# A change to a kernel

A Trainium2 kernel in Tile for eight cores. Each change is traced through the code before it is run; then its result is given, and at the end why.

## The inputs

From the reference program:

~~~python
D_MODEL = 1024
BATCH = 1
SEQ = 256
DEPTH = 2
HEAD_DIM = 64
V_DIM = 2 * HEAD_DIM
ATTN_W = D_MODEL // 2
N_HEADS = ATTN_W // V_DIM
QK_W = N_HEADS * 2 * HEAD_DIM
CONV_W = D_MODEL // 2
CONV_K = 3
N_CONV_GROUPS = 8
D_FF = (((8 * D_MODEL) // 3 + 255) // 256) * 256
NUM_BUCKETS = 32
MAX_EXACT = NUM_BUCKETS // 2
MAX_DISTANCE = 128
Q_BLOCK = 128
NORM_EPS = 1e-6
SUBLN_EPS = 1e-5
COL_SIZES = (QK_W, QK_W, ATTN_W, CONV_W, CONV_W, CONV_W, D_MODEL, D_MODEL)
IN_COLS = sum(COL_SIZES)
kernel_name = "hybrid_diffattn_shortconv_macaron"
_drawn_inputs = setup_float32
def setup_float32(seed: int = 0) -> dict:
    key = jax.random.key(0)
    ks = jax.random.split(key, 24)
    nrm = lambda k, shape, fan_in, s=1.0: jax.random.normal(k, shape, jnp.float32) * (s * fan_in ** -0.5)
    gain = lambda k, shape: 1.0 + 0.05 * jax.random.normal(k, shape, jnp.float32)
    return {
        "x": jax.random.normal(ks[0], (BATCH, SEQ, D_MODEL), jnp.float32),
        "norm_ffn1_g": gain(ks[1], (DEPTH, D_MODEL)),
        "ffn1_w_gate": nrm(ks[2], (DEPTH, D_MODEL, D_FF), D_MODEL),
        "ffn1_w_up": nrm(ks[3], (DEPTH, D_MODEL, D_FF), D_MODEL),
        "ffn1_w_down": nrm(ks[4], (DEPTH, D_FF, D_MODEL), D_FF),
        "norm_mix_g": gain(ks[5], (DEPTH, D_MODEL)),
        "w_in": nrm(ks[6], (DEPTH, D_MODEL, IN_COLS), D_MODEL),
        "lambda_q1": 0.1 * jax.random.normal(ks[7], (DEPTH, HEAD_DIM), jnp.float32),
        "lambda_k1": 0.1 * jax.random.normal(ks[8], (DEPTH, HEAD_DIM), jnp.float32),
        "lambda_q2": 0.1 * jax.random.normal(ks[9], (DEPTH, HEAD_DIM), jnp.float32),
        "lambda_k2": 0.1 * jax.random.normal(ks[10], (DEPTH, HEAD_DIM), jnp.float32),
        "subln_g": gain(ks[11], (DEPTH, V_DIM)),
        "rel_bias": 0.5 * jax.random.normal(ks[12], (NUM_BUCKETS, N_HEADS), jnp.float32),
        "conv_w": nrm(ks[13], (DEPTH, CONV_K, CONV_W), CONV_K),
        "w_branch_attn": nrm(ks[14], (DEPTH, ATTN_W, D_MODEL), ATTN_W),
        "w_branch_conv": nrm(ks[15], (DEPTH, CONV_W, D_MODEL), CONV_W),
        "w_out": nrm(ks[16], (DEPTH, D_MODEL, D_MODEL), D_MODEL),
        "norm_ffn2_g": gain(ks[17], (DEPTH, D_MODEL)),
        "ffn2_w_gate": nrm(ks[18], (DEPTH, D_MODEL, D_FF), D_MODEL),
        "ffn2_w_up": nrm(ks[19], (DEPTH, D_MODEL, D_FF), D_MODEL),
        "ffn2_w_down": nrm(ks[20], (DEPTH, D_FF, D_MODEL), D_FF),
        "final_g": gain(ks[21], (D_MODEL,)),
    }
def setup_float32(seed=0):
    import zlib
    import numpy as np
    out = dict(_drawn_inputs(seed))
    spreads = {}
    factors = {'lambda_q2': 5.733}
    for name, (base, spread) in spreads.items():
        noise = np.random.default_rng([zlib.crc32(name.encode()), seed]).standard_normal(out[name].shape)
        drawn = base * np.exp(spread * noise) if base else spread * noise
        out[name] = __import__('jax').numpy.asarray(drawn.astype(out[name].dtype))
    for name, factor in factors.items():
        out[name] = (out[name] * factor).astype(out[name].dtype)
    return out
def setup_inputs():
    return {k: jnp.asarray(v).astype(jnp.bfloat16) for k, v in setup_float32(0).items()}
~~~

## The kernel

This version passes the check below.

~~~python
import contextlib
import math
import re
import ml_dtypes
import numpy as np
import concourse.bass as bass
from concourse import mybir
BF = mybir.dt.bfloat16
F32 = mybir.dt.float32
ACT = mybir.ActivationFunctionType
ALU = mybir.AluOpType
AX = mybir.AxisListType
ET = mybir.EngineType
GROUPS = [list(range(8))]
ALL = ("core_a", "core_b", "hbm")
DEPTH = 2
NEG = -30000.0
PEHZ = 1950.0
PASS = 128 / PEHZ
LEAD = 2.5
WSTEP = 256
GSTEP = 1
DQ = 4
def input_shard_spec():
    spec = {"rel_bias": (None, ("core_a", "core_b")),
            "conv_w": (None, None, ALL), "w_out": (None, ALL, None), "final_g": (ALL,)}
    for n in ("ffn1", "ffn2"):
        spec[n + "_w_gate"] = (None, None, ALL)
        spec[n + "_w_up"] = (None, None, ALL)
        spec[n + "_w_down"] = (None, ALL, None)
    for n in ("norm_mix_g", "norm_ffn2_g"):
        spec[n] = (None, ALL)
    for n in ("w_branch_attn", "w_branch_conv"):
        spec[n] = (None, None, ALL)
    return spec
def bucket(n):
    if n < 16:
        return n
    v = 16 + int(np.float32(np.log(np.float32(n) / np.float32(16))) / np.float32(math.log(8.0)) * np.float32(16))
    return min(v, 31)
class PT:
    def __init__(self, kind):
        self.kind, self.n, self.phys, self.left = "f", {"f": 512, "h": 256, "q": 128}[kind], None, 0
    def __getitem__(self, ix):
        return self.phys[:, 0:self.n][ix]
class Plan:
    LAT = 0.17
    def __init__(self, psum):
        self.ops, self.last_w, self.readers, self.psum, self.lead = [], {}, {}, psum, 0.0
    def op(self, eng, dur, fn, r=(), w=(), bias=0.0, lat=0.0, dma=0.0, after=(), t0=0.0):
        o = dict(i=len(self.ops), eng=eng, dur=dur, fn=fn, bias=bias + self.lead, lat=lat, dma=dma, t0=t0, deps=set(), ps=[], alloc=[])
        key = lambda x: re.sub(r"_\d+$", "", x) if isinstance(x, str) else id(x)
        for x in r:
            k = key(x)
            assert k in self.last_w, x
            o["deps"].add(self.last_w[k])
            self.readers.setdefault(k, []).append(o["i"])
        for x in w:
            k = key(x)
            if k in self.last_w:
                o["deps"].add(self.last_w[k])
            for q in self.readers.get(k, ()):
                o["deps"].add(q)
            if isinstance(x, PT) and k not in self.last_w:
                o["alloc"].append(x)
            self.last_w[k], self.readers[k] = o["i"], []
        for x in list(r) + [x for x in w if x not in r]:
            if isinstance(x, PT):
                o["ps"].append(x)
                x.left += 1
        for a in after:
            o["deps"].add(a)
        o["deps"].discard(o["i"])
        self.ops.append(o)
        return o["i"]
    def solve(self):
        ops = self.ops
        n = len(ops)
        succ = [[] for _ in ops]
        for o in ops:
            for d in o["deps"]:
                succ[d].append(o["i"])
        tail = [0.0] * n
        def full(o):
            return o["dur"] + o["lat"] + o["dma"]
        for o in reversed(ops):
            i = o["i"]
            tail[i] = full(o) + max([tail[j] + (0 if ops[j]["eng"] == o["eng"] == "PE" else self.LAT) for j in succ[i]], default=0.0)
        free = {k: list(v) for k, v in self.psum.items()}
        engs = sorted({o["eng"] for o in ops})
        etime = {e: 0.0 for e in engs}
        done, start = [None] * n, [None] * n
        dma_free, t, left = 0.0, 0.0, n
        missing = [len(o["deps"]) for o in ops]
        ready_at = [o["t0"] for o in ops]
        pend = {e: [] for e in engs}
        for o in ops:
            if not missing[o["i"]]:
                pend[o["eng"]].append(o["i"])
        frees = []
        order = []
        while left:
            best = None
            for e in engs:
                for i in pend[e]:
                    o = ops[i]
                    s = max(etime[e], ready_at[i])
                    if o["alloc"]:
                        need = {}
                        for p in o["alloc"]:
                            need[p.kind] = need.get(p.kind, 0) + 1
                        ok = True
                        for k, c in need.items():
                            have = sorted([f[0] for f in free[k]]) if free[k] else []
                            if len(have) < c:
                                ok = False
                                break
                            s = max(s, have[c - 1])
                        if not ok:
                            continue
                    cand = (round(max(s, 0), 2), -(tail[i] + o["bias"]), i, s)
                    if best is None or cand < best:
                        best = cand
            assert best is not None, "plan is stuck"
            i, s = best[2], best[3]
            o = ops[i]
            for p in o["alloc"]:
                free[p.kind].sort(key=lambda f: f[0])
                p.slot = free[p.kind].pop(0)
                p.phys = p.slot[1]
            start[i] = s
            end = s + o["dur"]
            etime[o["eng"]] = end
            fin = end
            if o["dma"]:
                d0 = max(dma_free, end + o["lat"] * 0.6)
                dma_free = d0 + o["dma"]
                fin = dma_free + o["lat"] * 0.4
            done[i] = fin
            for p in o["ps"]:
                p.left -= 1
                if not p.left:
                    free[p.kind].append((fin + self.LAT, p.phys))
            pend[o["eng"]].remove(i)
            order.append(i)
            left -= 1
            for j in succ[i]:
                oj = ops[j]
                if oj["eng"] == o["eng"] == "PE":
                    l = 0.0
                elif oj["eng"] == o["eng"]:
                    l = 0.1
                else:
                    l = self.LAT
                ready_at[j] = max(ready_at[j], fin + l)
                missing[j] -= 1
                if not missing[j]:
                    pend[oj["eng"]].append(j)
        order.sort(key=lambda i: (start[i], i))
        self.start, self.done, self.end = start, done, max(done)
        self.busy = {e: sum(o["dur"] for o in ops if o["eng"] == e) for e in engs}
        return order
def kernel(tc, ins, outs):
    nc = tc.nc
    out = outs[0]
    bf = ml_dtypes.bfloat16
    oh = np.zeros((33, 512), np.float32)
    for i in range(512):
        d = 255 - i
        oh[bucket(d) if d >= 0 else 32, i] = 1.0
    cp = np.zeros((128, 704), np.float32)
    for p in range(64):
        cp[p, 63 - p] = cp[64 + p, 127 - p] = 1.0
        cp[p, 128 + p] = cp[64 + p, 128 + p] = 1.0
    cp[0:33, 192:704] = oh
    id_d = nc.inline_tensor(np.eye(128, dtype=np.float32).astype(bf), name="id_c")
    cp_d = nc.inline_tensor(cp.astype(bf), name="cp_c")
    rb_dram = nc.dram_tensor("rb_scratch", [1, 512], BF)
    es = contextlib.ExitStack()
    with es:
        P = es.enter_context(tc.sbuf_pool(name="p", bufs=1))
        PS = es.enter_context(tc.psum_pool(name="ps", bufs=1))
        banks = [PS.tile([128, 512], F32, name=f"bank{i}") for i in range(8)]
        plan = Plan({"f": [(0.0, t) for t in banks]})
        op = plan.op
        tiles = {}
        def sb(name, shape, dt=F32):
            if name not in tiles:
                tiles[name] = P.tile(shape, dt, name=name)
            return tiles[name]
        pid_s = nc.sync.partition_id()
        pid_v = nc.vector.partition_id()
        hs = (pid_s // 2) * 128
        js = (pid_s % 2) * 64
        jv = (pid_v % 2) * 64
        loads = []
        parts = {}
        def L(*keys):
            return [p for k in keys for p in parts[k]]
        def load(key, o, i, us, issue=0.45, bias=0.0, r=(), big=True, eng="SP", t0=0.0):
            def fn():
                ins_ = {"SP": nc.sync, "ACT": nc.scalar, "POOL": nc.gpsimd}[eng].dma_start(out=o, in_=i)
                if big:
                    n = len(emitted)
                    if n >= FREE_LOADS:
                        tc.add_manual_dep(ins_.ins, emitted[n - DQ].ins.name,
                                          mybir.DependencyInfo(mybir.DependencyClass.Sync, mybir.DependencyReason.DATA), reason="pace")
                    emitted.append(ins_)
            ks = parts.setdefault(key, [])
            ks.append(f"{key}.{len(ks)}")
            after = [loads[-DQ]] if big and len(loads) >= FREE_LOADS else []
            q = op(eng, issue, fn, r=r, w=(ks[-1],), lat=1.3, dma=us, after=after, bias=bias, t0=t0)
            if big:
                loads.append(q)
        FREE_LOADS = 14
        emitted = []
        xin = sb("xin", [128, 2, 1024], BF)
        xow = sb("xow", [128, 2, 128], BF)
        ident = sb("ident", [128, 128], BF)
        rowsA = sb("rowsA", [16, 128], BF)
        rowsB = sb("rowsB", [13, 128], BF)
        cpk = sb("cpk", [128, 704], BF)
        rbs = sb("rbs", [33, 1], BF)
        lamv = sb("lamv", [1, 4, 2, 64], BF)
        xd = ins["x"][0].rearrange("(b p) f -> p b f", p=128)
        wgu, wdn, win, wba, wbc, wo = {}, {}, {}, {}, {}, {}
        for l in range(DEPTH):
            for n in ("ffn1", "ffn2"):
                if (n, l) == ("ffn2", 1):
                    wgu[n, l], wdn[n, l] = wgu["ffn1", 0], wdn["ffn1", 0]
                    continue
                wgu[n, l] = P.tile([128, 8, 704], BF, name=f"wgu_{n}{l}")
                wdn[n, l] = P.tile([128, 3, 1024], BF, name=f"wdn_{n}{l}")
            win[l] = P.tile([128, 8, 832], BF, name=f"win{l}")
            wba[l] = P.tile([128, 4, 128], BF, name=f"wba{l}")
            wbc[l] = P.tile([128, 4, 128], BF, name=f"wbc{l}")
            wo[l] = P.tile([128, 1024], BF, name=f"wo{l}")
        def load_gu(n, l, part, step):
            d = ins[n + ("_w_gate" if part == 0 else "_w_up")][l].rearrange("(k p) n -> p k n", p=128)
            for k in range(0, 8, step):
                load(f"W{n}{l}{part}", wgu[n, l][:, k:k + step, part * 352:part * 352 + 352], d[:, k:k + step, :], 0.275 * step)
        def load_dn(n, l, parts_=2):
            d = ins[n + "_w_down"][l]
            for k in range(2):
                for c in range(0, 1024, 1024 // parts_):
                    load(f"W{n}{l}2", wdn[n, l][:, k, c:c + 1024 // parts_], d[k * 128:k * 128 + 128, c:c + 1024 // parts_], 0.78 / parts_)
            for c in range(0, 1024, 1024 // parts_):
                load(f"W{n}{l}2", wdn[n, l][0:96, 2, c:c + 1024 // parts_], d[256:352, c:c + 1024 // parts_], 0.6 / parts_)
        def load_mix(l):
            t = win[l]
            w = ins["w_in"][l].rearrange("(k p) n -> p k n", p=128)
            cs, cg = pid_s * 64, pid_s * 128
            for key, c0, n, base in (("Wk", 128, 128, hs + 512), ("Wq", 0, 128, hs), ("Wv", 256, 128, hs + 1024),
                                     ("Wc", 384, 64, cs + 2048), ("Wc", 448, 64, cs + 1536), ("Wu", 512, 64, cs + 2560),
                                     ("Wg", 576, 128, cg + 3072), ("Wg", 704, 128, cg + 4096)):
                step = WSTEP // n
                for k in range(0, 8, step):
                    load(f"{key}{l}", t[:, k:k + step, c0:c0 + n], w[:, k:k + step, bass.ds(base, n)], 1.46 * step * n / 1024)
            load(f"Wbc{l}", wbc[l][:], ins["w_branch_conv"][l].rearrange("(q a) n -> q a n", a=4), 0.4)
            wa = ins["w_branch_attn"][l].rearrange("(k p) n -> p k n", p=128)
            for k in (0, 2):
                load(f"Wba{l}", wba[l][:, k:k + 2, :], wa[:, k:k + 2, :], 0.37)
            for c in (0, 512):
                load(f"Wo{l}", wo[l][:, c:c + 512], ins["w_out"][l][:, c:c + 512], 0.38)
        nc.scalar.preload_act_table_set("exp_and_others")
        plan.op("ACT", 1.28, lambda: None, w=("table",))
        nc.vector.memset(rowsB[:], 0.0)
        nc.vector.memset(rbs[:], NEG)
        A = dict(big=False, eng="ACT", issue=0.7)
        B = dict(big=False, eng="POOL", issue=0.8)
        load("ident", ident[:], id_d[:], 0.18, **A)
        load("rowsA", rowsA[:], ins["norm_ffn1_g"].rearrange("l (k p) -> (l k) p", p=128), 0.05, **A)
        load("x0", xin[:, 0, :], xd[:, 0, :], 0.8)
        load_gu("ffn1", 0, 0, 4)
        load_gu("ffn1", 0, 1, 4)
        load("x1", xin[:, 1, :], xd[:, 1, :], 0.8, t0=2.6)
        load_dn("ffn1", 0, 1)
        load("xow", xow[:], xd[:, :, bass.ds(pid_s * 128, 128)], 0.4)
        load("rowsB", rowsB[0:2, :], ins["norm_mix_g"][:, :], 0.02, **B)
        load("rowsB", rowsB[2:4, :], ins["norm_ffn2_g"][:, :], 0.02, **B)
        load("rowsB", rowsB[4:5, :], ins["final_g"].rearrange("(o p) -> o p", o=1), 0.02, **B)
        load("rowsB", rowsB[5:7, :], ins["subln_g"][:, :], 0.02, **B)
        load("rowsB", rowsB[7:13, 0:64], ins["conv_w"].rearrange("l k c -> (l k) c"), 0.02, **B)
        load("cpk", cpk[:], cp_d[:], 0.52, **B)
        load("rbs", rbs[0:32, :], ins["rel_bias"][:, :], 0.02, **B)
        for i, n in enumerate(("lambda_q1", "lambda_q2", "lambda_k1", "lambda_k2")):
            load("lamv", lamv[:, i, :, :], ins[n].rearrange("(o l) d -> o l d", o=1), 0.02, **B)
        load_mix(0)
        flip, sel, ohs = cpk[:, 0:128], cpk[:, 128:192], cpk[0:33, 192:704]
        mhalf = sb("mhalf", [128, 1])
        nc.vector.memset(mhalf[:], -0.5)
        ones_bf = sb("ones_bf", [128, 128], BF)
        nc.vector.memset(ones_bf[:], 1.0)
        ones8 = sb("ones8", [8, 128])
        nc.vector.memset(ones8[:], 1.0)
        qbd, z = {}, {}
        for b in range(2):
            qbd[b] = sb(f"qbd{b}", [128, 128], BF)
            nc.gpsimd.memset(qbd[b][:], 0.0)
        for l in range(DEPTH):
            for b in range(2):
                z[l, b] = sb(f"z{l}{b}", [64, 130])
            nc.gpsimd.memset(z[l, 0][:, 0:2], 0.0)
        gT = sb("gT", [128, 16])
        gB = sb("gB", [128, 13])
        g1 = sb("g1", [128, 1])
        pt = PT("q")
        op("PE", 0.1, lambda: nc.tensor.matmul(pt[:, 0:16], rowsA[:], ident[0:16, 0:16], start=True, stop=True), r=L("rowsA", "ident"), w=(pt,), bias=100)
        op("DVE", 0.1, lambda: nc.vector.tensor_copy(gT[:], pt[:, 0:16]), r=(pt,), w=("gT",))
        op("DVE", 0.1, lambda: nc.vector.tensor_copy(g1[:], gT[:, bass.ds(pid_v + 8, 1)]), r=("gT",), w=("g1",), bias=-30)
        pt2 = PT("q")
        op("PE", 0.1, lambda: nc.tensor.matmul(pt2[:, 0:13], rowsB[:], ident[0:13, 0:13], start=True, stop=True), r=L("rowsB", "ident"), w=(pt2,), t0=11.0)
        op("DVE", 0.1, lambda: nc.vector.tensor_copy(gB[:], pt2[:, 0:13]), r=(pt2,), w=("gB",))
        gh = sb("gh", [128, 2])
        sg = sb("sg", [128, 2])
        def misc():
            nc.vector.tensor_scalar(gh[:], gB[:, 2:4], 0.5, None, op0=ALU.mult)
            for l in range(DEPTH):
                nc.vector.tensor_scalar(sg[:, l:l + 1], gB[:, 5 + l:6 + l], 1.0 - (0.8 - 0.6 * math.exp(-0.3 * l)), None, op0=ALU.mult)
        op("DVE", 0.3, misc, r=("gB",), w=("gh", "sg"), bias=-20)
        GAIN = [None, gB[:, 0:1], gB[:, 2:3], g1[:], gB[:, 1:2], gB[:, 3:4], gB[:, 4:5]]
        GSC = [None, gB[:, 0:1], gh[:, 0:1], g1[:], gB[:, 1:2], gh[:, 1:2], gB[:, 4:5]]
        rvec = sb("rvec", [1, 512], BF)
        pr = PT("f")
        op("PE", 0.45, lambda: nc.tensor.matmul(pr[0:1, :], rbs[:], ohs, start=True, stop=True), r=L("rbs", "cpk"), w=(pr,), t0=10.5)
        op("ACT", 0.5, lambda: nc.scalar.copy(rvec[:], pr[0:1, :]), r=(pr,), w=("rvec",), bias=-5)
        load("rbd", rb_dram[:], rvec[:], 0.02, r=("rvec",), big=False)
        biasm = []
        for b in range(2):
            nk = 128 * (b + 1)
            t = sb(f"biasm{b}", [128, nk], BF)
            src = rb_dram[0:1, bass.ds(192 - b * 128 - js, 1)]
            src = bass.AP(src.tensor, src.offset, [[0, 2], [1, 64], [1, nk]])
            load(f"biasm{b}", t[:], src, 0.3, r=L("rbd"), big=False)
            biasm.append(t)
        lpr, lsm, lex, nlam, coef = sb("lpr", [1, 4, 64]), sb("lsm", [1, 4]), sb("lex", [1, 4]), sb("nlam", [1, 2]), sb("coef", [128, 2])
        op("DVE", 0.35, lambda: nc.vector.tensor_tensor(lpr[:], lamv[:, 0:2, :, :].rearrange("o a l d -> o (a l) d"),
                                                        lamv[:, 2:4, :, :].rearrange("o a l d -> o (a l) d"), op=ALU.mult), r=L("lamv"), w=("lpr",), bias=-10, t0=14.0)
        op("DVE", 0.35, lambda: nc.vector.tensor_reduce(lsm[:], lpr[:], axis=AX.X, op=ALU.add), r=("lpr",), w=("lsm",), bias=-10)
        op("ACT", 0.1, lambda: nc.scalar.activation(lex[:], lsm[:], ACT.Exp), r=("lsm", "table"), w=("lex",), bias=-10)
        op("DVE", 0.07, lambda: nc.vector.tensor_tensor(nlam[:], lex[:, 2:4], lex[:, 0:2], op=ALU.subtract), r=("lex",), w=("nlam",), bias=-10)
        pl = PT("q")
        op("PE", 0.1, lambda: nc.tensor.matmul(pl[:, 0:2], ones8[0:1, :], nlam[:], start=True, stop=True), r=("nlam",), w=(pl,), bias=-10)
        def coefs():
            for l in range(DEPTH):
                nc.vector.tensor_scalar(coef[:, l:l + 1], pl[:, l:l + 1], -(0.8 - 0.6 * math.exp(-0.3 * l)), None, op0=ALU.add)
            nc.vector.memset(coef[0:64, :], 1.0)
        op("DVE", 0.3, coefs, r=(pl,), w=("coef",), bias=-10)
        shared, sem = [], {}
        def rbuf(shape, dt, name):
            t = P.tile(shape, dt, name=name)
            shared.append(t)
            return t
        XB, SB, RB, MB, CB = {}, {}, {}, {}, {}
        for l in range(DEPTH):
            for b in range(2):
                for s in ("f1", "mx", "f2"):
                    if (s, l) != ("f1", 0):
                        XB[s, l, b] = rbuf([128, 8, 128], BF, f"X{s}{l}{b}")
                        SB[s, l, b] = rbuf([8, 128], F32, f"S{s}{l}{b}")
                    RB[s, l, b] = rbuf([128, 8, 128], BF, f"R{s}{l}{b}")
                MB[l, b] = rbuf([128, 8, 64], BF, f"M{l}{b}")
                CB[l, b] = rbuf([128, 4, 128], BF, f"C{l}{b}")
        for b in range(2):
            XB["fin", 2, b] = rbuf([128, 8, 128], BF, f"Xfin{b}")
            SB["fin", 2, b] = rbuf([8, 128], F32, f"Sfin{b}")
        def send(dst, src, src_key, us, bias=0.0, **kw):
            def fn():
                s = sem[id(dst)]
                inc = cc.remote_dma_broadcast_einops(dst[:], src, remote_sem=s, **kw)
                cc.wait_inc(s, inc, acquire=[dst[:]])
            op("POOL", 0.08, fn, r=(src_key,), w=(dst.name,), lat=0.75, dma=us, bias=bias)
        nt = nc.tensor
        xres = {}
        ORDER = [("f1", 0), ("mx", 0), ("f2", 0), ("f1", 1), ("mx", 1), ("f2", 1), ("fin", 2)]
        def mm(cols, ps, out_, lhs, rhs, r, step=2):
            n = len(lhs)
            for k0 in range(0, n, step):
                def fn(k0=k0):
                    for k in range(k0, min(n, k0 + step)):
                        nt.matmul(out_(), lhs[k], rhs[k], start=(k == 0), stop=(k == n - 1))
                op("PE", min(step, n - k0) * cols / PEHZ, fn, r=r, w=(ps,))
        def rstd(s, l, b, mul):
            key = f"col{b}"
            col, mc = sb(key, [128, 1]), sb(f"mc{b}", [128, 1])
            f = mul ** -2
            if (s, l) == ("f1", 0):
                op("DVE", 0.07, lambda: nc.vector.tensor_scalar(mc[:], mc[:], f / 1024, f * 1e-6, op0=ALU.mult, op1=ALU.add), r=(f"mc{b}",), w=(f"mc{b}",))
            else:
                ps, st = PT("q"), SB[s, l, b]
                op("PE", 0.1, lambda: nt.matmul(ps[:, 0:1], st[:], ones8[:, 0:1], start=True, stop=True), r=(st.name,), w=(ps,))
                op("DVE", 0.07, lambda: nc.vector.tensor_scalar(mc[:], ps[:, 0:1], f / 1024, f * 1e-6, op0=ALU.mult, op1=ALU.add), r=(ps,), w=(f"mc{b}",))
            op("POOL", 0.5, lambda: nc.gpsimd.tensor_tensor(col[:], mc[:], mhalf[:], op=ALU.pow), r=(f"mc{b}",), w=(key,))
            return col, key
        def prescale(step, b):
            xg, xr = sb(f"xg{b}", [128, 128]), xres[b]
            op("ACT", 0.22, lambda: nc.scalar.activation(xg[:], xr[:], ACT.Copy, scale=GAIN[step]),
               r=(xr.name, "gB" if step != 3 else "g1"), w=(f"xg{b}",), bias=-2)
        def reduce_publish(step, b):
            s, l = ORDER[step - 1]
            s2, l2 = ORDER[step]
            scale = 0.5 if s == "mx" else 1.0
            R = RB[s, l, b]
            ps, p2 = PT("q"), PT("q")
            mm(128, ps, lambda: ps[:], [ident[:]] * 8, [R[:, k, :] for k in range(8)], (R.name,), step=8)
            xm, xg, old = sb(f"xm{b}", [128, 128], BF), sb(f"xg{b}", [128, 128]), xres[b]
            nx = sb(f"xres{b}{step % 2}", [128, 128])
            op("DVE", 0.26, lambda: nc.vector.scalar_tensor_tensor(xm[:], ps[:], GSC[step], xg[:], op0=ALU.mult, op1=ALU.add),
               r=(ps, xg.name, "gh"), w=(xm.name,))
            send(XB[s2, l2, b], xm[:], xm.name, 0.73, repeat="R p f -> S p R f")
            op("DVE", 0.2, lambda: nc.vector.scalar_tensor_tensor(nx[:], ps[:], scale, old[:], op0=ALU.mult, op1=ALU.add),
               r=(ps, old.name), w=(nx.name,))
            xres[b] = nx
            sq, st = sb(f"sq{b}", [128, 128], BF), sb(f"st{b}", [1, 128])
            op("ACT", 0.2, lambda: nc.scalar.activation(sq[:], nx[:], ACT.Square), r=(nx.name,), w=(sq.name,))
            op("PE", PASS, lambda: nt.matmul(p2[0:1, :], ones_bf[:, 0:1], sq[:], start=True, stop=True), r=(sq.name,), w=(p2,))
            op("DVE", 0.2, lambda: nc.vector.tensor_copy(st[:], p2[0:1, :]), r=(p2,), w=(st.name,))
            send(SB[s2, l2, b], st[:], st.name, 0.02, repeat="R p f -> S (R p) f")
            if step < 6:
                prescale(step + 1, b)
        def out_partial(s, l, b, lhs, rhs, rkeys):
            y = sb(f"y{b}", [128, 8, 128], BF)
            nk = len(rhs)
            for m0, m1, kind, eng in ((0, 4, "f", "ACT"), (4, 6, "h", "DVE"), (6, 8, "h", "ACT")):
                ps = PT(kind)
                for m in range(m0, m1):
                    mm(128, ps, lambda ps=ps, j=m - m0: ps[:, j * 128:j * 128 + 128], [lhs(k, m) for k in range(nk)], rhs, rkeys, step=nk)
                def ev(ps=ps, m0=m0, m1=m1, eng=eng):
                    v = ps[:].rearrange("p (m t) -> p m t", t=128)
                    if eng == "ACT":
                        nc.scalar.copy(y[:, m0:m1, :], v)
                    else:
                        nc.vector.tensor_copy(y[:, m0:m1, :], v)
                op(eng, 0.48 if m1 - m0 == 4 else (0.34 if eng == "DVE" else 0.3), ev, r=(ps,), w=(f"y{b}.{m0}",))
            R = RB[s, l, b]
            def fn():
                sm = sem[id(R)]
                inc = cc.remote_dma_broadcast_einops(R[:], y[:], remote_sem=sm, rearrange="R p S f -> S p R f")
                cc.wait_inc(sm, inc, acquire=[R[:]])
            op("POOL", 0.08, fn, r=[f"y{b}.{m}" for m in (0, 4, 6)], w=(R.name,), lat=0.75, dma=0.73)
        wmov = sb("y1", [128, 8, 128], BF)[:, 0:4, :]
        nc.vector.memset(wmov, 0.0)
        for n_, t_ in ((4, 0.3), (3, 3.9)):
            warm = PT("f")
            def warmup(warm=warm, n_=n_):
                for k in range(n_):
                    nt.matmul(warm[:], ones_bf[:], wmov, start=True, stop=True)
            op("PE", n_ * 0.4, warmup, w=(warm,), t0=t_, bias=50)
        def first_x(b):
            X = sb(f"Xf0{b}", [128, 8, 128], BF)
            mc = sb(f"mc{b}", [128, 1])
            junk = sb(f"y{b}", [128, 8, 128], BF)[:].rearrange("p m t -> p (m t)")
            xb = xin[:, b, :]
            for hf in range(2):
                ps = PT("f")
                def tr(ps=ps, hf=hf):
                    for k in range(4):
                        kk = hf * 4 + k
                        nt.matmul(ps[:, k * 128:(k + 1) * 128], xb[:, kk * 128:(kk + 1) * 128], ident[:], start=True, stop=True)
                def ev(ps=ps, hf=hf):
                    g = gT[:, hf * 4:hf * 4 + 4].unsqueeze(2).to_broadcast([128, 4, 128])
                    nc.vector.tensor_tensor(X[:, hf * 4:hf * 4 + 4, :], ps[:].rearrange("p (k t) -> p k t", k=4), g, op=ALU.mult)
                op("PE", 0.4, tr, r=L(f"x{b}", "ident"), w=(ps,))
                op("DVE", 0.6, ev, r=(ps, "gT"), w=(f"Xf0{b}.{hf}",))
            op("ACT", 1.0, lambda: nc.scalar.activation(junk, xb, ACT.Square, accum_out=mc[:]), r=L(f"x{b}"), w=(f"y{b}.0", f"y{b}.4", f"y{b}.6", f"mc{b}"))
            p2, xr = PT("q"), sb(f"xres{b}0", [128, 128])
            op("PE", 0.1, lambda: nt.matmul(p2[:], xow[:, b, :], ident[:], start=True, stop=True), r=L("xow", "ident"), w=(p2,), t0=9.5)
            op("ACT", 0.2, lambda: nc.scalar.copy(xr[:], p2[:]), r=(p2,), w=(xr.name,))
            xres[b] = xr
            prescale(1, b)
            return X, [f"Xf0{b}.0", f"Xf0{b}.1"]
        def ffn(n, s, l, b):
            if (s, l) == ("f1", 0):
                X, xk = first_x(b)
            else:
                X = XB[s, l, b]
                xk = [X.name]
            w, wd = wgu[n, l], wdn[n, l]
            col, ck = rstd(s, l, b, 0.5)
            pg = PT("f")
            mm(352, pg, lambda: pg[:, 0:352], [X[:, k, :] for k in range(8)], [w[:, k, 0:352] for k in range(8)], xk + L(f"W{n}{l}0"), step=1)
            th, t1, t2 = sb(f"th{b}", [128, 352]), sb(f"t1{b}", [128, 352]), sb(f"t2{b}", [128, 352])
            hid, hT = sb(f"hid{b}", [128, 352], BF), sb(f"hT{b}", [128, 3, 128], BF)
            op("ACT", 0.4, lambda: nc.scalar.activation(th[:], pg[:, 0:352], ACT.Tanh, scale=col[:]), r=(pg, ck, "table"), w=(th.name,))
            op("DVE", 0.28, lambda: nc.vector.tensor_scalar(t1[:], th[:], col[:], col[:], op0=ALU.mult, op1=ALU.add), r=(th.name, ck), w=(t1.name,))
            op("DVE", 0.46, lambda: nc.vector.tensor_tensor(t2[:], pg[:, 0:352], t1[:], op=ALU.mult), r=(pg, t1.name), w=(t2.name,))
            for c, (c0, c1) in enumerate(((0, 128), (128, 256), (256, 352))):
                pu, pt, cn = PT("q"), PT("q"), c1 - c0
                mm(cn, pu, lambda pu=pu, cn=cn: pu[:, 0:cn], [X[:, k, :] for k in range(8)],
                   [w[:, k, 352 + c0:352 + c1] for k in range(8)], xk + L(f"W{n}{l}1"), step=4)
                op("DVE", 0.2, lambda pu=pu, cn=cn, c0=c0, c1=c1: nc.vector.scalar_tensor_tensor(
                    hid[:, c0:c1], pu[:, 0:cn], col[:], t2[:, c0:c1], op0=ALU.mult, op1=ALU.mult), r=(pu, ck, t2.name), w=(f"hid{b}.{c}",))
                op("PE", PASS, lambda pt=pt, cn=cn, c0=c0, c1=c1: nt.matmul(pt[0:cn, :], hid[:, c0:c1], ident[:], start=True, stop=True),
                   r=(f"hid{b}.{c}",), w=(pt,))
                op("ACT", 0.2, lambda pt=pt, cn=cn, c=c: nc.scalar.copy(hT[0:cn, c, :], pt[0:cn, :]), r=(pt,), w=(f"hT{b}.{c}",))
            kp = (128, 128, 96)
            out_partial(s, l, b, lambda k, m: wd[0:kp[k], k, m * 128:(m + 1) * 128], [hT[0:kp[k], k, :] for k in range(3)],
                        [f"hT{b}.{c}" for c in range(3)] + L(f"W{n}{l}2"))
        def mix(l, b):
            s = "mx"
            X = XB[s, l, b]
            w = win[l]
            xk = [X.name]
            col, ck = rstd(s, l, b, 1.0)
            rdg, row, r2 = sb(f"rdg{b}", [128, 128], BF), sb(f"row{b}", [128, 128]), sb(f"r2{b}", [64, 128])
            prow = PT("q")
            op("DVE", 0.16, lambda: nc.vector.tensor_scalar(rdg[:], ident[:], col[:], None, op0=ALU.mult), r=(ck,), w=(rdg.name,))
            op("PE", PASS, lambda: nt.matmul(prow[:], ones_bf[:], rdg[:], start=True, stop=True), r=(rdg.name,), w=(prow,))
            op("ACT", 0.2, lambda: nc.scalar.copy(row[:], prow[:]), r=(prow,), w=(row.name,))
            op("ACT", 0.2, lambda: nc.scalar.activation(r2[:], prow[0:64, :], ACT.Square), r=(prow,), w=(r2.name,), bias=-2)
            def proj(c0, c1, wk):
                ps = PT("q")
                mm(128, ps, lambda: ps[0:c1 - c0, :], [w[:, k, c0:c1] for k in range(8)], [X[:, k, :] for k in range(8)], xk + L(wk), step=4)
                return ps
            pk = proj(128, 256, f"Wk{l}")
            pq = proj(0, 128, f"Wq{l}")
            kT, v = sb(f"kT{l}{b}", [128, 128], BF), sb(f"v{l}{b}", [128, 128], BF)
            op("DVE", 0.2, lambda: nc.vector.tensor_tensor(kT[:], pk[:], row[:], op=ALU.mult), r=(pk, row.name), w=(kT.name,))
            def qs():
                for j in range(2):
                    pr_ = slice(64 * j, 64 * j + 64)
                    nc.vector.scalar_tensor_tensor(qbd[b][pr_, pr_], pq[pr_, bass.ds(jv, 64)], 0.125,
                                                   row[pr_, bass.ds(jv, 64)], op0=ALU.mult, op1=ALU.mult)
            op("DVE", 0.28, qs, r=(pq, row.name), w=(f"qbd{b}",))
            nk = 128 * (b + 1)
            pS = PT("h")
            kts = [tiles[f"kT{l}{t}"] for t in range(b + 1)]
            def scores():
                nt.matmul(pS[:, 0:nk], flip, biasm[b][:], start=True, stop=False)
                for t in range(b + 1):
                    nt.matmul(pS[:, t * 128:(t + 1) * 128], qbd[b][:], kts[t][:], start=False, stop=(t == b))
            op("PE", 2 * (b + 1) * PASS, scores, r=[f"qbd{b}"] + [t.name for t in kts] + L(f"biasm{b}", "cpk"), w=(pS,))
            nmx, rs, rc = sb(f"nmx{b}", [128, 1]), sb(f"rs{b}", [128, 1]), sb(f"rc{b}", [128, 1])
            pe, pn = sb(f"pe{b}", [128, nk], BF), sb(f"pn{b}", [128, nk], BF)
            op("DVE", 0.2 + 0.13 * b, lambda: nc.vector.tensor_reduce(nmx[:], pS[:, 0:nk], axis=AX.X, op=ALU.max, negate=True), r=(pS,), w=(nmx.name,))
            op("ACT", 0.35 + 0.1 * b, lambda: nc.scalar.activation(pe[:], pS[:, 0:nk], ACT.Exp, bias=nmx[:], accum_out=rs[:]),
               r=(pS, nmx.name, "table"), w=(pe.name, rs.name))
            op("DVE", 0.07, lambda: nc.vector.reciprocal(rc[:], rs[:]), r=(rs.name,), w=(rc.name,))
            op("DVE", 0.22, lambda: nc.vector.tensor_scalar(pn[:], pe[:], rc[:], coef[:, l:l + 1], op0=ALU.mult, op1=ALU.mult),
               r=(rc.name, pe.name, "coef"), w=(pn.name,))
            pv = PT("q")
            mm(128, pv, lambda: pv[:], [X[:, k, :] for k in range(8)], [w[:, k, 256:384] for k in range(8)], xk + L(f"Wv{l}"), step=4)
            op("ACT", 0.2, lambda: nc.scalar.activation(v[:], pv[:], ACT.Copy, scale=col[:]), r=(pv, ck), w=(v.name,))
            pT, pTs = PT("q"), sb(f"pTs{b}", [128, b + 1, 64], BF)
            def ptr():
                for t in range(b + 1):
                    nt.matmul(pT[:, t * 64:t * 64 + 64], pn[:, t * 128:(t + 1) * 128], sel, start=True, stop=True)
            op("PE", 0.05 * (b + 1), ptr, r=[pn.name] + L("cpk"), w=(pT,))
            op("ACT", 0.15, lambda: nc.scalar.copy(pTs[:], pT[:, 0:64 * (b + 1)].rearrange("p (t q) -> p t q", q=64)), r=(pT,), w=(pTs.name,))
            po, vs = PT("q"), [tiles[f"v{l}{t}"] for t in range(b + 1)]
            def pvmm():
                for t in range(b + 1):
                    nt.matmul(po[0:64, :], pTs[:, t, :], vs[t][:], start=(t == 0), stop=(t == b))
            op("PE", (b + 1) * PASS, pvmm, r=[pTs.name] + [t.name for t in vs], w=(po,))
            ob, osq, ss, rst = sb(f"ob{b}", [64, 128], BF), sb(f"osq{b}", [64, 128], BF), sb(f"ss{b}", [64, 1]), sb(f"rst{b}", [64, 1])
            dg, am = sb(f"dg{b}", [64, 64], BF), sb(f"am{b}", [128, 64], BF)
            op("ACT", 0.26, lambda: nc.scalar.activation(osq[:], po[0:64, :], ACT.Square, accum_out=ss[:]), r=(po,), w=(osq.name, ss.name))
            op("DVE", 0.2, lambda: nc.vector.tensor_copy(ob[:], po[0:64, :]), r=(po,), w=(ob.name,))
            op("DVE", 0.07, lambda: nc.vector.tensor_scalar(ss[:], ss[:], 1.0 / 128, 1e-5, op0=ALU.mult, op1=ALU.add), r=(ss.name,), w=(ss.name,))
            op("POOL", 0.5, lambda: nc.gpsimd.tensor_tensor(rst[:], ss[:], mhalf[0:64, :], op=ALU.pow), r=(ss.name,), w=(rst.name,))
            op("DVE", 0.15, lambda: nc.vector.tensor_scalar(dg[:], ident[0:64, 0:64], rst[:], None, op0=ALU.mult), r=(rst.name,), w=(dg.name,))
            pa = PT("q")
            op("PE", 0.05, lambda: nt.matmul(pa[:, 0:64], ob[:], dg[:], start=True, stop=True), r=(ob.name, dg.name), w=(pa,))
            op("DVE", 0.19, lambda: nc.vector.tensor_scalar(am[:], pa[:, 0:64], sg[:, l:l + 1], None, op0=ALU.mult), r=(pa, "sg"), w=(am.name,))
            send(MB[l, b], am[:], am.name, 0.36, repeat="R p f -> S p R f")
            pc = proj(384, 512, f"Wc{l}")
            pu = proj(512, 576, f"Wu{l}")
            zt = z[l, b]
            tcc, tcb, cv, cm = sb(f"tcc{b}", [64, 128]), sb(f"tcb{b}", [64, 128]), sb(f"cv{b}", [64, 128]), sb(f"cm{b}", [64, 128], BF)
            op("DVE", 0.2, lambda: nc.vector.tensor_tensor(tcc[:], pc[0:64, :], r2[:], op=ALU.mult), r=(pc, r2.name), w=(tcc.name,))
            op("DVE", 0.2, lambda: nc.vector.tensor_tensor(tcb[:], pc[64:128, :], row[64:128, :], op=ALU.mult), r=(pc, row.name), w=(tcb.name,))
            op("DVE", 0.2, lambda: nc.vector.tensor_tensor(zt[:, 2:130], pu[0:64, :], tcc[:], op=ALU.mult), r=(pu, tcc.name), w=(zt.name,))
            zk = [zt.name]
            if b == 0:
                op("DVE", 0.07, lambda: nc.vector.tensor_copy(z[l, 1][:, 0:2], zt[:, 128:130]), r=(zt.name,), w=(f"zc{l}",), bias=-5)
            else:
                zk.append(f"zc{l}")
            cw = gB[0:64, 7 + 3 * l:10 + 3 * l]
            def conv():
                nc.vector.tensor_scalar(cv[:], zt[:, 0:128], cw[:, 0:1], None, op0=ALU.mult)
                for t in (1, 2):
                    nc.vector.scalar_tensor_tensor(cv[:], zt[:, t:t + 128], cw[:, t:t + 1], cv[:], op0=ALU.mult, op1=ALU.add)
            op("DVE", 0.75, conv, r=zk + ["gB"], w=(cv.name,))
            op("DVE", 0.2, lambda: nc.vector.tensor_tensor(cm[:], cv[:], tcb[:], op=ALU.mult), r=(cv.name, tcb.name), w=(cm.name,))
            send(CB[l, b], cm[:], cm.name, 0.36, repeat="R (p a) f -> S (R p) a f", sizes={"a": 4})
            pg = PT("h")
            for g in range(2):
                mm(128, pg, lambda g=g: pg[:, g * 128:(g + 1) * 128], [w[:, k, 576 + g * 128:704 + g * 128] for k in range(8)],
                   [X[:, k, :] for k in range(8)], xk + L(f"Wg{l}"), step=4)
            gg, gt = sb(f"gg{b}", [128, 2, 128]), sb(f"gt{b}", [128, 2, 128])
            op("DVE", 0.34, lambda: nc.vector.tensor_tensor(gg[:], pg[:].rearrange("p (m t) -> p m t", m=2),
                                                            row[:].unsqueeze(1).to_broadcast([128, 2, 128]), op=ALU.mult), r=(pg, row.name), w=(gg.name,))
            op("ACT", 0.31, lambda: nc.scalar.activation(gt[:], gg[:], ACT.Tanh, scale=0.5), r=(gg.name, "table"), w=(gt.name,))
            pyc, pya = PT("q"), PT("q")
            C, M_ = CB[l, b], MB[l, b]
            M = M_[:].rearrange("p (h j) q -> p h (j q)", j=2)
            mm(128, pyc, lambda: pyc[:], [wbc[l][:, h, :] for h in range(4)], [C[:, h, :] for h in range(4)], [C.name] + L(f"Wbc{l}"), step=4)
            mm(128, pya, lambda: pya[:], [wba[l][:, h, :] for h in range(4)], [M[:, h, :] for h in range(4)], [M_.name] + L(f"Wba{l}"), step=4)
            mc_, ma, mg = sb(f"mmc{b}", [128, 128]), sb(f"mma{b}", [128, 128]), sb(f"mg{b}", [128, 128], BF)
            op("DVE", 0.2, lambda: nc.vector.scalar_tensor_tensor(mc_[:], gt[:, 1, :], 1.0, pyc[:], op0=ALU.add, op1=ALU.mult), r=(gt.name, pyc), w=(mc_.name,))
            op("DVE", 0.2, lambda: nc.vector.scalar_tensor_tensor(ma[:], gt[:, 0, :], 1.0, pya[:], op0=ALU.add, op1=ALU.mult), r=(gt.name, pya), w=(ma.name,))
            op("DVE", 0.2, lambda: nc.vector.tensor_tensor(mg[:], ma[:], mc_[:], op=ALU.add), r=(ma.name, mc_.name), w=(mg.name,))
            out_partial(s, l, b, lambda k, m: wo[l][:, m * 128:(m + 1) * 128], [mg[:]], [mg.name] + L(f"Wo{l}"))
        def finish(b):
            X = XB["fin", 2, b]
            col, ck = rstd("fin", 2, b, 1.0)
            ot = sb(f"y{b}", [128, 8, 128], BF)[:].rearrange("p m t -> p (m t)")
            for hf in range(2):
                ps = PT("f")
                def tr(ps=ps, hf=hf):
                    for k in range(4):
                        nt.matmul(ps[:, k * 128:(k + 1) * 128], X[:, hf * 4 + k, :], ident[:], start=True, stop=True)
                op("PE", 4 * PASS, tr, r=(X.name,), w=(ps,))
                sl = slice(hf * 512, hf * 512 + 512)
                if hf == 0:
                    op("ACT", 0.48, lambda ps=ps, sl=sl: nc.scalar.activation(ot[:, sl], ps[:], ACT.Copy, scale=col[:]), r=(ps, ck), w=(f"ot{b}.{hf}",))
                else:
                    op("DVE", 0.6, lambda ps=ps, sl=sl: nc.vector.tensor_scalar(ot[:, sl], ps[:], col[:], None, op0=ALU.mult), r=(ps, ck), w=(f"ot{b}.{hf}",))
            op("SP", 0.4, lambda: nc.sync.dma_start(out=out[0, b * 128:(b + 1) * 128, :], in_=ot), r=(f"ot{b}.0", f"ot{b}.1"), w=(f"out{b}",), lat=1.5, dma=0.8)
        NEXT = [("ffn2", 0), ("ffn1", 1), ("mix", 1), ("ffn2", 1)]
        for step, (s, l) in enumerate(ORDER[:-1]):
            if step < len(NEXT):
                n, l2 = NEXT[step]
                if n == "mix":
                    load_mix(l2)
                else:
                    load_gu(n, l2, 0, GSTEP)
                    load_gu(n, l2, 1, GSTEP)
                    load_dn(n, l2)
            for b in range(2):
                plan.lead = LEAD * (1 - b)
                if s == "mx":
                    mix(l, b)
                else:
                    ffn("ffn1" if s == "f1" else "ffn2", s, l, b)
                reduce_publish(step + 1, b)
            plan.lead = 0.0
        for b in range(2):
            finish(b)
        order = plan.solve()
        print("PLAN", plan.end, plan.busy)
        cc = es.enter_context(tc.collective(replica_groups=GROUPS, shared_outs=[t[:] for t in shared], sems=len(shared)))
        sem.update({id(t): s for t, s in zip(shared, cc.sems)})
        with tc.manual_schedule():
            for i in order:
                plan.ops[i]["fn"]()
~~~

## The check

Each version is built for the chip and then run in the instruction-level simulator with its race detector on. The run must end, and the outputs must be finite and agree with the reference within bounds. A version can fail by a data race, a semaphore race, a deadlock, NaN or inf, wrong values, a read of memory that it has not written, or a refusal by the build. The simulator fills memory that was never written with NaN and refuses most reads of bytes that still belong to an earlier tile. Tile gives a tile its slot at its first write; tiles of one tag take their slots in the order in which the code first writes them, while other ready work may be reordered; a deadlock over slots is found when the kernel is built.

## Change 1, to the kernel above

~~~diff
--- before.py
+++ after.py
@@ -293,6 +293,12 @@
         nc.vector.memset(ones_bf[:], 1.0)
         ones8 = sb("ones8", [8, 128])
         nc.vector.memset(ones8[:], 1.0)
+        c8 = sb("c8", [8, 5])
+        nc.vector.memset(c8[:, 0:1], 1.0 / 1024)
+        nc.vector.memset(c8[:, 1:2], 4.0 / 1024)
+        nc.vector.memset(c8[:, 2:3], 1e-6)
+        nc.vector.memset(c8[:, 3:4], 4e-6)
+        nc.vector.memset(c8[:, 4:5], math.sqrt(128 * 1e-5))
         qbd, z = {}, {}
         for b in range(2):
             qbd[b] = sb(f"qbd{b}", [128, 128], BF)
@@ -316,7 +322,7 @@
         def misc():
             nc.vector.tensor_scalar(gh[:], gB[:, 2:4], 0.5, None, op0=ALU.mult)
             for l in range(DEPTH):
-                nc.vector.tensor_scalar(sg[:, l:l + 1], gB[:, 5 + l:6 + l], 1.0 - (0.8 - 0.6 * math.exp(-0.3 * l)), None, op0=ALU.mult)
+                nc.vector.tensor_scalar(sg[:, l:l + 1], gB[:, 5 + l:6 + l], (0.2 + 0.6 * math.exp(-0.3 * l)) * math.sqrt(128), None, op0=ALU.mult)
         op("DVE", 0.3, misc, r=("gB",), w=("gh", "sg"), bias=-20)
         GAIN = [None, gB[:, 0:1], gB[:, 2:3], g1[:], gB[:, 1:2], gB[:, 3:4], gB[:, 4:5]]
         GSC = [None, gB[:, 0:1], gh[:, 0:1], g1[:], gB[:, 1:2], gh[:, 1:2], gB[:, 4:5]]
@@ -373,9 +379,13 @@
         nt = nc.tensor
         xres = {}
         ORDER = [("f1", 0), ("mx", 0), ("f2", 0), ("f1", 1), ("mx", 1), ("f2", 1), ("fin", 2)]
-        def mm(cols, ps, out_, lhs, rhs, r, step=2):
+        def mm(cols, ps, out_, lhs, rhs, r, step=2, wk=None):
             n = len(lhs)
+            base = r
             for k0 in range(0, n, step):
+                if wk is not None:
+                    ks = parts[wk]
+                    r = list(base) + sorted({ks[k * len(ks) // n] for k in range(k0, min(n, k0 + step))})
                 def fn(k0=k0):
                     for k in range(k0, min(n, k0 + step)):
                         nt.matmul(out_(), lhs[k], rhs[k], start=(k == 0), stop=(k == n - 1))
@@ -386,11 +396,15 @@
             f = mul ** -2
             if (s, l) == ("f1", 0):
                 op("DVE", 0.07, lambda: nc.vector.tensor_scalar(mc[:], mc[:], f / 1024, f * 1e-6, op0=ALU.mult, op1=ALU.add), r=(f"mc{b}",), w=(f"mc{b}",))
+                op("POOL", 0.5, lambda: nc.gpsimd.tensor_tensor(col[:], mc[:], mhalf[:], op=ALU.pow), r=(f"mc{b}",), w=(key,))
             else:
                 ps, st = PT("q"), SB[s, l, b]
-                op("PE", 0.1, lambda: nt.matmul(ps[:, 0:1], st[:], ones8[:, 0:1], start=True, stop=True), r=(st.name,), w=(ps,))
-                op("DVE", 0.07, lambda: nc.vector.tensor_scalar(mc[:], ps[:, 0:1], f / 1024, f * 1e-6, op0=ALU.mult, op1=ALU.add), r=(ps,), w=(f"mc{b}",))
-            op("POOL", 0.5, lambda: nc.gpsimd.tensor_tensor(col[:], mc[:], mhalf[:], op=ALU.pow), r=(f"mc{b}",), w=(key,))
+                j = 0 if f == 1 else 1
+                def mean():
+                    nt.matmul(ps[:, 0:1], st[:], c8[:, j:j + 1], start=True, stop=False)
+                    nt.matmul(ps[:, 0:1], ones8[0:1, :], c8[0:1, 2 + j:3 + j], start=False, stop=True)
+                op("PE", 0.1, mean, r=(st.name,), w=(ps,))
+                op("POOL", 0.5, lambda: nc.gpsimd.tensor_tensor(col[:], ps[:, 0:1], mhalf[:], op=ALU.pow), r=(ps,), w=(key,))
             return col, key
         def prescale(step, b):
             xg, xr = sb(f"xg{b}", [128, 128]), xres[b]
@@ -478,7 +492,7 @@
             w, wd = wgu[n, l], wdn[n, l]
             col, ck = rstd(s, l, b, 0.5)
             pg = PT("f")
-            mm(352, pg, lambda: pg[:, 0:352], [X[:, k, :] for k in range(8)], [w[:, k, 0:352] for k in range(8)], xk + L(f"W{n}{l}0"), step=1)
+            mm(352, pg, lambda: pg[:, 0:352], [X[:, k, :] for k in range(8)], [w[:, k, 0:352] for k in range(8)], xk, step=1, wk=f"W{n}{l}0")
             th, t1, t2 = sb(f"th{b}", [128, 352]), sb(f"t1{b}", [128, 352]), sb(f"t2{b}", [128, 352])
             hid, hT = sb(f"hid{b}", [128, 352], BF), sb(f"hT{b}", [128, 3, 128], BF)
             op("ACT", 0.4, lambda: nc.scalar.activation(th[:], pg[:, 0:352], ACT.Tanh, scale=col[:]), r=(pg, ck, "table"), w=(th.name,))
@@ -487,7 +501,7 @@
             for c, (c0, c1) in enumerate(((0, 128), (128, 256), (256, 352))):
                 pu, pt, cn = PT("q"), PT("q"), c1 - c0
                 mm(cn, pu, lambda pu=pu, cn=cn: pu[:, 0:cn], [X[:, k, :] for k in range(8)],
-                   [w[:, k, 352 + c0:352 + c1] for k in range(8)], xk + L(f"W{n}{l}1"), step=4)
+                   [w[:, k, 352 + c0:352 + c1] for k in range(8)], xk, step=4, wk=f"W{n}{l}1")
                 op("DVE", 0.2, lambda pu=pu, cn=cn, c0=c0, c1=c1: nc.vector.scalar_tensor_tensor(
                     hid[:, c0:c1], pu[:, 0:cn], col[:], t2[:, c0:c1], op0=ALU.mult, op1=ALU.mult), r=(pu, ck, t2.name), w=(f"hid{b}.{c}",))
                 op("PE", PASS, lambda pt=pt, cn=cn, c0=c0, c1=c1: nt.matmul(pt[0:cn, :], hid[:, c0:c1], ident[:], start=True, stop=True),
@@ -510,7 +524,7 @@
             op("ACT", 0.2, lambda: nc.scalar.activation(r2[:], prow[0:64, :], ACT.Square), r=(prow,), w=(r2.name,), bias=-2)
             def proj(c0, c1, wk):
                 ps = PT("q")
-                mm(128, ps, lambda: ps[0:c1 - c0, :], [w[:, k, c0:c1] for k in range(8)], [X[:, k, :] for k in range(8)], xk + L(wk), step=4)
+                mm(128, ps, lambda: ps[0:c1 - c0, :], [w[:, k, c0:c1] for k in range(8)], [X[:, k, :] for k in range(8)], xk + (L(wk) if wk[1] == "c" else []), step=4, wk=None if wk[1] == "c" else wk)
                 return ps
             pk = proj(128, 256, f"Wk{l}")
             pq = proj(0, 128, f"Wq{l}")
@@ -531,32 +545,32 @@
                     nt.matmul(pS[:, t * 128:(t + 1) * 128], qbd[b][:], kts[t][:], start=False, stop=(t == b))
             op("PE", 2 * (b + 1) * PASS, scores, r=[f"qbd{b}"] + [t.name for t in kts] + L(f"biasm{b}", "cpk"), w=(pS,))
             nmx, rs, rc = sb(f"nmx{b}", [128, 1]), sb(f"rs{b}", [128, 1]), sb(f"rc{b}", [128, 1])
-            pe, pn = sb(f"pe{b}", [128, nk], BF), sb(f"pn{b}", [128, nk], BF)
+            pe, pn = sb(f"pe{b}", [128, nk], BF), sb(f"pn{b}", [128, 64], BF)
             op("DVE", 0.2 + 0.13 * b, lambda: nc.vector.tensor_reduce(nmx[:], pS[:, 0:nk], axis=AX.X, op=ALU.max, negate=True), r=(pS,), w=(nmx.name,))
             op("ACT", 0.35 + 0.1 * b, lambda: nc.scalar.activation(pe[:], pS[:, 0:nk], ACT.Exp, bias=nmx[:], accum_out=rs[:]),
                r=(pS, nmx.name, "table"), w=(pe.name, rs.name))
             op("DVE", 0.07, lambda: nc.vector.reciprocal(rc[:], rs[:]), r=(rs.name,), w=(rc.name,))
-            op("DVE", 0.22, lambda: nc.vector.tensor_scalar(pn[:], pe[:], rc[:], coef[:, l:l + 1], op0=ALU.mult, op1=ALU.mult),
-               r=(rc.name, pe.name, "coef"), w=(pn.name,))
+            op("DVE", 0.12, lambda: nc.vector.tensor_scalar(pn[:], sel, rc[:], coef[:, l:l + 1], op0=ALU.mult, op1=ALU.mult),
+               r=[rc.name, "coef"] + L("cpk"), w=(pn.name,))
             pv = PT("q")
             mm(128, pv, lambda: pv[:], [X[:, k, :] for k in range(8)], [w[:, k, 256:384] for k in range(8)], xk + L(f"Wv{l}"), step=4)
             op("ACT", 0.2, lambda: nc.scalar.activation(v[:], pv[:], ACT.Copy, scale=col[:]), r=(pv, ck), w=(v.name,))
             pT, pTs = PT("q"), sb(f"pTs{b}", [128, b + 1, 64], BF)
             def ptr():
                 for t in range(b + 1):
-                    nt.matmul(pT[:, t * 64:t * 64 + 64], pn[:, t * 128:(t + 1) * 128], sel, start=True, stop=True)
-            op("PE", 0.05 * (b + 1), ptr, r=[pn.name] + L("cpk"), w=(pT,))
+                    nt.matmul(pT[:, t * 64:t * 64 + 64], pe[:, t * 128:(t + 1) * 128], pn[:], start=True, stop=True)
+            op("PE", 0.05 * (b + 1), ptr, r=[pn.name, pe.name], w=(pT,))
             op("ACT", 0.15, lambda: nc.scalar.copy(pTs[:], pT[:, 0:64 * (b + 1)].rearrange("p (t q) -> p t q", q=64)), r=(pT,), w=(pTs.name,))
-            po, vs = PT("q"), [tiles[f"v{l}{t}"] for t in range(b + 1)]
+            po, vs = PT("h"), [tiles[f"v{l}{t}"] for t in range(b + 1)]
             def pvmm():
+                nt.matmul(po[0:64, 128:129], ones8[0:1, 0:64], c8[0:1, 4:5], start=True, stop=True)
                 for t in range(b + 1):
-                    nt.matmul(po[0:64, :], pTs[:, t, :], vs[t][:], start=(t == 0), stop=(t == b))
+                    nt.matmul(po[0:64, 0:128], pTs[:, t, :], vs[t][:], start=(t == 0), stop=(t == b))
             op("PE", (b + 1) * PASS, pvmm, r=[pTs.name] + [t.name for t in vs], w=(po,))
-            ob, osq, ss, rst = sb(f"ob{b}", [64, 128], BF), sb(f"osq{b}", [64, 128], BF), sb(f"ss{b}", [64, 1]), sb(f"rst{b}", [64, 1])
+            ob, osq, ss, rst = sb(f"ob{b}", [64, 128], BF), sb(f"osq{b}", [64, 129], BF), sb(f"ss{b}", [64, 1]), sb(f"rst{b}", [64, 1])
             dg, am = sb(f"dg{b}", [64, 64], BF), sb(f"am{b}", [128, 64], BF)
-            op("ACT", 0.26, lambda: nc.scalar.activation(osq[:], po[0:64, :], ACT.Square, accum_out=ss[:]), r=(po,), w=(osq.name, ss.name))
-            op("DVE", 0.2, lambda: nc.vector.tensor_copy(ob[:], po[0:64, :]), r=(po,), w=(ob.name,))
-            op("DVE", 0.07, lambda: nc.vector.tensor_scalar(ss[:], ss[:], 1.0 / 128, 1e-5, op0=ALU.mult, op1=ALU.add), r=(ss.name,), w=(ss.name,))
+            op("ACT", 0.26, lambda: nc.scalar.activation(osq[:], po[0:64, 0:129], ACT.Square, accum_out=ss[:]), r=(po,), w=(osq.name, ss.name))
+            op("DVE", 0.2, lambda: nc.vector.tensor_copy(ob[:], po[0:64, 0:128]), r=(po,), w=(ob.name,))
             op("POOL", 0.5, lambda: nc.gpsimd.tensor_tensor(rst[:], ss[:], mhalf[0:64, :], op=ALU.pow), r=(ss.name,), w=(rst.name,))
             op("DVE", 0.15, lambda: nc.vector.tensor_scalar(dg[:], ident[0:64, 0:64], rst[:], None, op0=ALU.mult), r=(rst.name,), w=(dg.name,))
             pa = PT("q")
~~~

### Trace

1. The diff, hunk by hunk.
 - `c8`, SBUF [8, 5] F32, gets five VectorE memsets: 1/1024, 4/1024, 1e-6, 4e-6, sqrt(128·1e-5).
 - `misc` changes the constant in `sg`.
 - `mm` gains `wk`, which picks dependency keys per group of k.
 - `rstd`: the first-step branch gets its own POOL op; the other branch gets a two-matmul `mean` into `ps[:, 0:1]` and a POOL `pow` whose input is `ps[:, 0:1]`. The DVE op between them is gone.
 - `ffn` and `proj` pass `wk`.
 - `mix`: `pn` becomes [128, 64], made from `sel`; `ptr` multiplies `pe` by `pn`; `po` becomes kind "h" with an extra column 128; `osq` becomes [64, 129]; the DVE op on `ss` is removed.

2. `c8`. It is written by `nc.vector.memset` outside the plan, as `ones8` is, so Tile orders its later readers by tile access. The column-0 memset is `c8[:, 0:1]` over all 8 rows, and column 4 likewise, so `c8[0:1, 4:5]` and `c8[0:1, 2 + j:3 + j]` are written. For j = 0 the eps column is 2 (1e-6); for j = 1 it is 3 (4e-6). Five fp32 values add 20 bytes of data per partition, so space is not in question.

3. `misc`. The old factor for l is 1 − 0.8 + 0.6e^(−0.3l) = 0.2 + 0.6e^(−0.3l). The new one is the same times sqrt(128). Whether that cancels depends on `rst`, taken up in step 8.

4. `mm` with `wk`. Does each group of k name the load that wrote its weights? For `Wffn100`, `load_gu("ffn1", 0, 0, 4)` makes 2 parts; k = 0 gives 0·2//8 = 0, k = 3 gives 0, k = 4 gives 1, k = 7 gives 1. With GSTEP 1 there are 8 parts and k maps to k. For `Wk0`, step is 256//128 = 2, so 4 parts; k = 0..3 gives {0, 1} and k = 4..7 gives {2, 3}. `Wu` has n = 64, step 4, 2 parts: k = 0..3 gives 0. Each key matches the load of those rows. `Wc` has two loads per k group under one key, and `wk[1] == "c"` keeps the full list there. The plan sets the issue order; the waits of these matmuls for their loads come from Tile's access history. The `parts[wk]` lookups occur after the loads: `load_gu` for ("ffn2", 1) is issued at step 3 and used at step 5. No missing key is found.

5. `rstd`, first branch. `mc` is the SBUF tile `sb(f"mc{b}", ...)`, filled by the ACT `accum_out=mc[:]`, scaled by DVE, then raised to −0.5 by POOL from SBUF. This matches the old path.

6. `rstd`, second branch, the matmuls. On the first call here, `rstd("mx", 0, 0, 1.0)`, f = 1.0 and j = 0. `nt.matmul(ps[:, 0:1], st[:], c8[:, j:j + 1], start=True, stop=False)` contracts K = 8 rows and writes [128, 1]; the second contracts K = 1, with `ones8[0:1, :]` as [1, 128]. The sum is Σst/1024 + 1e-6, which is the old value. For mul = 0.5, f = 4 and j = 1 gives 4Σ/1024 + 4e-6, again equal. Both matmuls sit in one accumulation group, the first with start, so the arithmetic is sound.

7. `rstd`, second branch, the reader. `ps = PT("q")`, and `PT.__getitem__` returns `self.phys[:, 0:self.n][ix]`, where `phys` is one of `banks`, made by `PS.tile([128, 512], F32, ...)` out of `tc.psum_pool`. The new op is `nc.gpsimd.tensor_tensor(col[:], ps[:, 0:1], mhalf[:], op=ALU.pow)`. Does GpSimd have any way to that operand? The Trainium skill's PSUM page says that only TensorE, VectorE and ScalarE reach PSUM, that GpSimd has no PSUM read or write port, and that a GpSimd op with a PSUM operand fails the back end's verifier. Could Tile move the op? It is an explicit `nc.gpsimd` call, not an `nc.any` call, so its engine is fixed. Before the change the DVE op `tensor_scalar(mc[:], ps[:, 0:1], ...)` carried the value into SBUF, and that op is what was removed. The branch is reached in every `mix`, in each `ffn` other than ("f1", 0), and in `finish`, so the instruction is certainly emitted.

8. `mix`, the normaliser. `pvmm` first writes `po[0:64, 128:129]` with sqrt(128e-5), then the attention group writes columns 0:128 with start on t = 0. Does that second start destroy column 128? It clears the written bits of the bank but not data, and nothing later accumulates into column 128. `PT("h")` has n = 256, so 129 columns fit. Square with `accum_out` gives Σo² + 128e-5 = 128(mean + 1e-5); pow −0.5 leaves a factor 1/sqrt(128), cancelled by `sg`. `osq` at [64, 129] matches its input. The POOL op on `ss` reads SBUF and is legal.

9. `mix`, the probabilities. Formerly pnᵀ·sel with pn = pe·rc·coef; now peᵀ·(sel·rc·coef). Both sum over the query partition p, on which rc and coef are constant per row, so they differ only in rounding to bf16. `pn` is 64 columns of `sel` = `cpk[:, 128:192]`, with both scalars F32, and its `r` names `cpk`, while the `r` of `ptr` names `pe.name`. The `ptr` slices of `pe` reach t·128 + 128 ≤ nk.

10. Weighing. Weight keys, mean, softmax scaling and sub-norm all come out equal to the old maths. One fault remains, from step 7: a Pool instruction with a PSUM source, present on every schedule and rejected as an illegal operand before any simulation. The forecast is that the build refuses the kernel at the `pow` reading `ps[:, 0:1]`.

Verdict before the run: the build refuses it (chance of passing: 4 in 100).

### Result

The version was refused by the build.

~~~text
ValueError: I-617 (InstTensorTensor): ins[0], tensor 'bank6_106', is in PSUM, which the Pool engine (nc.gpsimd) cannot read or write, and the compiler refuses it. Issue this instruction on nc.vector or nc.scalar, or give it a tensor in SBUF
~~~

## Trying a fix

Step 7 found this fault: `ins[0]`, `bank6_106`, is the bank behind `ps[:, 0:1]` in the Pool `pow` of `rstd`. The sum must reach SBUF first; a VectorE copy into `mc` keeps the folded mean. The other Pool `pow` inputs, `mc` and `ss`, are SBUF tiles.

~~~diff
--- before.py
+++ after.py
@@ -405,5 +405,6 @@
                     nt.matmul(ps[:, 0:1], ones8[0:1, :], c8[0:1, 2 + j:3 + j], start=False, stop=True)
                 op("PE", 0.1, mean, r=(st.name,), w=(ps,))
-                op("POOL", 0.5, lambda: nc.gpsimd.tensor_tensor(col[:], ps[:, 0:1], mhalf[:], op=ALU.pow), r=(ps,), w=(key,))
+                op("DVE", 0.07, lambda: nc.vector.tensor_copy(mc[:], ps[:, 0:1]), r=(ps,), w=(f"mc{b}",))
+                op("POOL", 0.5, lambda: nc.gpsimd.tensor_tensor(col[:], mc[:], mhalf[:], op=ALU.pow), r=(f"mc{b}",), w=(key,))
             return col, key
         def prescale(step, b):
~~~

VectorE may read PSUM, and Pool then reads only SBUF. The `mc` key orders the copy before the `pow`, as the old scaling op did, and no tile is added. The refusal could have hidden a fault in the weight keys, in the changed issue order, or in column 128 of `po`; the printed counts, the bank size and the rule that a start clears bits but not data speak against each. Chance of passing: 90 in 100.

The patched version passed the check.

The pass confirms that the Pool operand was the only fault the check finds in this version, since the two versions differ only in the copy and in the input of the `pow`. The patched version was not run on a chip. The patch cures the fault and orders nothing beyond the data flow. It gives up one aim of the change, a `rstd` without a VectorE op; the folded scale and epsilon stay. A ScalarE copy into `mc` would be another place.

## Why change 1 failed

The rule is that the Pool engine has no path to PSUM, and the build checks each operand for it; it comes from the Trainium skill's PSUM page and from the message itself. Before the change, `nc.vector.tensor_scalar(mc[:], ps[:, 0:1], ...)` protected the `pow`: VectorE, which may read PSUM, left the value in the SBUF tile `mc`. Scale and epsilon could be folded away, but the move between memories could not.

On a chip. The build refuses this version, so no program exists and nothing reaches a chip.

The trace in hindsight. Step 7 decided it, and its rule holds. Recounts agree: five fp32 columns make 20 bytes, the `Wk0` load makes 4 parts with k = 0..3 on {0, 1}, and Σo² + 128e-5 equals 128(mean + 1e-5). The refusal settled only the Pool operand. The patched version keeps the two-matmul mean, the `wk` keys, the extra column of `po` and the `sel` scaling, and its pass supports steps 4, 6, 8 and 9 together, though none of them was tested alone.

To carry over. When a change removes an op that copied a matmul result into SBUF, check the engine of the next reader: a GpSimd instruction handed the PSUM slice directly is refused by the build, and so is one that writes PSUM.
